# Rework of how the last pair of output chunks is accumulated, evacuated and normalised at the phase boundaries (PE, ACT and DVE schedules)

A Trainium2 kernel in raw Bass, reviewed for correctness before it was run.

## The reference

~~~python
import math
import jax, jax.numpy as jnp
from jax import lax
import numpy as np
D_MODEL = 1024
BATCH = 1
SEQ = 512
DEPTH = 2
N_MIXERS = 2
N_SSM_LAYERS = (DEPTH + 1) // 2
N_ATTN_LAYERS = DEPTH // 2
SSM_EXPAND = 2
D_INNER = SSM_EXPAND * D_MODEL
SSM_HEAD_DIM = 64
SSM_HEADS = D_INNER // SSM_HEAD_DIM
SSM_GROUPS = 8
SSM_STATE = 128
SSM_CONV = 4
SSM_CHUNK = 128
SSM_CONV_DIM = D_INNER + 2 * SSM_GROUPS * SSM_STATE
SSM_IN_DIM = 2 * D_INNER + 2 * SSM_GROUPS * SSM_STATE + SSM_HEADS
ATTN_HEAD_DIM = 64
ATTN_HEADS = D_MODEL // (2 * ATTN_HEAD_DIM)
ATTN_V_DIM = 2 * ATTN_HEAD_DIM
Q_BLOCK = 128
D_FF = 2816
FFN_CONV = 3
RMS_EPS = 1e-6
kernel_name = "hybrid_ssd_diffattn_convffn"
def rmsnorm(x, g):
    xf = x.astype(jnp.float32)
    y = xf * lax.rsqrt(jnp.mean(xf * xf, axis=-1, keepdims=True) + RMS_EPS)
    return (y * g.astype(jnp.float32)).astype(x.dtype)
def causal_dwconv(x, w, b):
    k_w = w.shape[0]
    s = x.shape[1]
    xp = jnp.pad(x, ((0, 0), (k_w - 1, 0), (0, 0)))
    y = xp[:, 0:s] * w[0]
    for k in range(1, k_w):
        y = y + xp[:, k:k + s] * w[k]
    return y + b
def ssd_chunked(xh, dA, Bm, Cm):
    b, s, h, p = xh.shape
    g, n = Bm.shape[2], Bm.shape[3]
    r = h // g
    l = SSM_CHUNK
    c = s // l
    x = xh.reshape(b, c, l, g, r, p)
    A = dA.reshape(b, c, l, g, r).transpose(0, 1, 3, 4, 2)
    Bc = Bm.reshape(b, c, l, g, n)
    Cc = Cm.reshape(b, c, l, g, n)
    A_cs = jnp.cumsum(A, axis=-1)
    causal = jnp.tril(jnp.ones((l, l), dtype=bool))
    seg = A_cs[..., :, None] - A_cs[..., None, :]
    L = jnp.exp(jnp.where(causal, seg, -jnp.inf))
    CB = jnp.einsum('bclgn,bcsgn->bcgls', Cc, Bc)
    y_diag = jnp.einsum('bcgls,bcgrls,bcsgrp->bclgrp', CB, L, x)
    decay = jnp.exp(A_cs[..., -1:] - A_cs)
    states = jnp.einsum('bcsgn,bcgrs,bcsgrp->bcgrpn', Bc, decay, x)
    chunk_decay = jnp.exp(A_cs[..., -1])
    def step(carry, inp):
        st, dec = inp
        return carry * dec[..., None, None] + st, carry
    init = jnp.zeros_like(states[:, 0])
    _, prev = lax.scan(step, init, (states.transpose(1, 0, 2, 3, 4, 5),
                                    chunk_decay.transpose(1, 0, 2, 3)))
    prev = prev.transpose(1, 0, 2, 3, 4, 5)
    y_off = jnp.einsum('bclgn,bcgrpn,bcgrl->bclgrp', Cc, prev, jnp.exp(A_cs))
    return (y_diag + y_off).reshape(b, s, h, p)
def mamba2_mixer(u, w_in, conv_w, conv_b, dt_bias, A_log, D_skip, norm_g, w_out):
    b, s, _ = u.shape
    f32 = jnp.float32
    proj = jnp.einsum('bsd,de->bse', u, w_in)
    z, xBC, dt = jnp.split(proj, [D_INNER, D_INNER + SSM_CONV_DIM], axis=-1)
    xBC = jax.nn.silu(causal_dwconv(xBC, conv_w, conv_b))
    xs, Bm, Cm = jnp.split(xBC, [D_INNER, D_INNER + SSM_GROUPS * SSM_STATE], axis=-1)
    xs = xs.reshape(b, s, SSM_HEADS, SSM_HEAD_DIM).astype(f32)
    Bm = Bm.reshape(b, s, SSM_GROUPS, SSM_STATE).astype(f32)
    Cm = Cm.reshape(b, s, SSM_GROUPS, SSM_STATE).astype(f32)
    dt = jax.nn.softplus(dt.astype(f32) + dt_bias.astype(f32))
    A = -jnp.exp(A_log.astype(f32))
    y = ssd_chunked(xs * dt[..., None], dt * A, Bm, Cm)
    y = y + xs * D_skip.astype(f32)[:, None]
    y = y.reshape(b, s, D_INNER) * jax.nn.silu(z.astype(f32))
    yg = y.reshape(b, s, SSM_GROUPS, D_INNER // SSM_GROUPS)
    yg = yg * lax.rsqrt(jnp.mean(yg * yg, axis=-1, keepdims=True) + RMS_EPS)
    y = yg.reshape(b, s, D_INNER) * norm_g.astype(f32)
    return jnp.einsum('bse,ed->bsd', y.astype(u.dtype), w_out)
def alibi_slopes(h):
    return jnp.exp2(-8.0 * jnp.arange(1, h + 1, dtype=jnp.float32) / h)
def diff_attention(u, w_qkv, lq1, lk1, lq2, lk2, subln_g, w_out, lambda_init):
    b, s, _ = u.shape
    f32 = jnp.float32
    H, dh = ATTN_HEADS, ATTN_HEAD_DIM
    qkv = jnp.einsum('bsd,de->bse', u, w_qkv)
    q, k, v = jnp.split(qkv, 3, axis=-1)
    q = q.reshape(b, s, H, 2, dh)
    k = k.reshape(b, s, H, 2, dh)
    v = v.reshape(b, s, H, ATTN_V_DIM)
    lam = (jnp.exp(jnp.sum(lq1.astype(f32) * lk1.astype(f32)))
           - jnp.exp(jnp.sum(lq2.astype(f32) * lk2.astype(f32))) + lambda_init)
    scale = dh ** -0.5
    slopes = alibi_slopes(H)
    kpos = jnp.arange(s)
    n_blk = s // Q_BLOCK
    def block(i):
        start = i * Q_BLOCK
        qb = lax.dynamic_slice_in_dim(q, start, Q_BLOCK, axis=1)
        sc = jnp.einsum('bqhtd,bkhtd->bhtqk', qb, k).astype(f32) * scale
        qpos = start + jnp.arange(Q_BLOCK)
        dist = (qpos[:, None] - kpos[None, :]).astype(f32)
        bias = -slopes[:, None, None, None] * dist
        sc = jnp.where(dist >= 0, sc + bias, -jnp.inf)
        pr = jax.nn.softmax(sc, axis=-1)
        a = pr[:, :, 0] - lam * pr[:, :, 1]
        return jnp.einsum('bhqk,bkhe->bqhe', a.astype(v.dtype), v)
    out = lax.map(block, jnp.arange(n_blk))
    out = out.transpose(1, 0, 2, 3, 4).reshape(b, s, H, ATTN_V_DIM)
    out = rmsnorm(out, subln_g) * (1.0 - lambda_init)
    return jnp.einsum('bse,ed->bsd', out.reshape(b, s, H * ATTN_V_DIM), w_out)
def conv_ffn(u, w_up, conv_w, conv_b, w_down):
    h = jnp.einsum('bsd,df->bsf', u, w_up)
    h = causal_dwconv(h, conv_w, conv_b)
    gate, up = jnp.split(h, 2, axis=-1)
    return jnp.einsum('bsf,fd->bsd', jax.nn.silu(gate) * up, w_down)
def setup_inputs(seed: int = 0) -> dict:
    key = jax.random.key(seed)
    ks = jax.random.split(key, 24)
    f32 = jnp.float32
    def nrm(k, shape, scale):
        return jax.random.normal(k, shape, f32) * scale
    NS, NA = N_SSM_LAYERS, N_ATTN_LAYERS
    dt0 = jnp.exp(jax.random.uniform(ks[4], (NS, SSM_HEADS), f32, math.log(1e-3), math.log(1e-1)))
    return {
        "x": nrm(ks[0], (BATCH, SEQ, D_MODEL), 1.0),
        "ssm_w_in": nrm(ks[1], (NS, D_MODEL, SSM_IN_DIM), D_MODEL ** -0.5),
        "ssm_conv_w": nrm(ks[2], (NS, SSM_CONV, SSM_CONV_DIM), SSM_CONV ** -0.5),
        "ssm_conv_b": nrm(ks[3], (NS, SSM_CONV_DIM), 0.02),
        "ssm_dt_bias": dt0 + jnp.log(-jnp.expm1(-dt0)),
        "ssm_A_log": jnp.log(jax.random.uniform(ks[5], (NS, SSM_HEADS), f32, 1.0, 16.0)),
        "ssm_D": 1.0 + nrm(ks[6], (NS, SSM_HEADS), 0.1),
        "ssm_norm_g": 1.0 + nrm(ks[7], (NS, D_INNER), 0.1),
        "ssm_w_out": nrm(ks[8], (NS, D_INNER, D_MODEL), D_INNER ** -0.5),
        "attn_w_qkv": nrm(ks[9], (NA, D_MODEL, 3 * D_MODEL), D_MODEL ** -0.5),
        "attn_lambda_q1": nrm(ks[10], (NA, ATTN_HEAD_DIM), 0.1),
        "attn_lambda_k1": nrm(ks[11], (NA, ATTN_HEAD_DIM), 0.1),
        "attn_lambda_q2": nrm(ks[12], (NA, ATTN_HEAD_DIM), 0.1),
        "attn_lambda_k2": nrm(ks[13], (NA, ATTN_HEAD_DIM), 0.1),
        "attn_subln_g": 1.0 + nrm(ks[14], (NA, ATTN_V_DIM), 0.1),
        "attn_w_out": nrm(ks[15], (NA, D_MODEL, D_MODEL), D_MODEL ** -0.5),
        "norm_mix_pre": 1.0 + nrm(ks[16], (DEPTH, D_MODEL), 0.1),
        "norm_mix_post": 1.0 + nrm(ks[17], (DEPTH, D_MODEL), 0.1),
        "norm_ffn_pre": 1.0 + nrm(ks[18], (DEPTH, D_MODEL), 0.1),
        "norm_ffn_post": 1.0 + nrm(ks[19], (DEPTH, D_MODEL), 0.1),
        "ffn_w_up": nrm(ks[20], (DEPTH, D_MODEL, 2 * D_FF), D_MODEL ** -0.5),
        "ffn_conv_w": nrm(ks[21], (DEPTH, FFN_CONV, 2 * D_FF), FFN_CONV ** -0.5),
        "ffn_conv_b": nrm(ks[22], (DEPTH, 2 * D_FF), 0.02),
        "ffn_w_down": nrm(ks[23], (DEPTH, D_FF, D_MODEL), D_FF ** -0.5),
    }
def reference(x, ssm_w_in, ssm_conv_w, ssm_conv_b, ssm_dt_bias, ssm_A_log, ssm_D, ssm_norm_g,
              ssm_w_out, attn_w_qkv, attn_lambda_q1, attn_lambda_k1, attn_lambda_q2,
              attn_lambda_k2, attn_subln_g, attn_w_out, norm_mix_pre, norm_mix_post,
              norm_ffn_pre, norm_ffn_post, ffn_w_up, ffn_conv_w, ffn_conv_b, ffn_w_down):
    for i in range(DEPTH):
        j = i // N_MIXERS
        hn = rmsnorm(x, norm_mix_pre[i])
        if i % N_MIXERS == 0:
            m = mamba2_mixer(hn, ssm_w_in[j], ssm_conv_w[j], ssm_conv_b[j], ssm_dt_bias[j],
                             ssm_A_log[j], ssm_D[j], ssm_norm_g[j], ssm_w_out[j])
        else:
            lambda_init = 0.8 - 0.6 * math.exp(-0.3 * i)
            m = diff_attention(hn, attn_w_qkv[j], attn_lambda_q1[j], attn_lambda_k1[j],
                               attn_lambda_q2[j], attn_lambda_k2[j], attn_subln_g[j],
                               attn_w_out[j], lambda_init)
        x = x + rmsnorm(m, norm_mix_post[i])
        hn = rmsnorm(x, norm_ffn_pre[i])
        f = conv_ffn(hn, ffn_w_up[i], ffn_conv_w[i], ffn_conv_b[i], ffn_w_down[i])
        x = x + rmsnorm(f, norm_ffn_post[i])
    return x
_drawn_inputs = setup_inputs
def setup_inputs(seed=0):
    import zlib
    import numpy as np
    out = dict(_drawn_inputs(seed))
    spreads = {}
    factors = {}
    for name, (base, spread) in spreads.items():
        noise = np.random.default_rng([zlib.crc32(name.encode()), seed]).standard_normal(out[name].shape)
        drawn = base * np.exp(spread * noise) if base else spread * noise
        out[name] = __import__('jax').numpy.asarray(drawn.astype(out[name].dtype))
    for name, factor in factors.items():
        out[name] = (out[name] * factor).astype(out[name].dtype)
    return out
~~~

## The kernel before

This version passed the check below.

Parts that the change does not touch are left out, as marked.

~~~python
import math
from contextlib import ExitStack, contextmanager
import numpy as np
import concourse.bass as bass
from concourse import mybir
F32 = mybir.dt.float32
F32R = mybir.dt.float32r
ALU = mybir.AluOpType
ACT = mybir.ActivationFunctionType
AX = mybir.AxisListType
P = 128
S = 512
NB = S // P
D = 1024
KC = D // P
DI = 2 * D
YC = DI // P
NG, HG, HD = 8, 4, 64
HS = NG * HG
SSM_T, FFN_T = 4, 3
NH, DH = 8, 64
DFF = 2816
FC = DFF // P
HU = FC // 2
UW = HU * P
EPS = 1e-6
QUAD = 32
LAMBDA_INIT = 0.8 - 0.6 * math.exp(-0.3 * 1)
MASKED = -1e30
NORM0 = 0
SSM0 = NORM0 + 8 * KC
SSMW = 4 * (SSM_T + 1) + 4
FFN0 = SSM0 + NG * SSMW
FFNW = 2 * (FFN_T + 1)
SUBLN = FFN0 + 2 * FC * FFNW
DTB = SUBLN + 1
ALOG = DTB + 1
NPAR = ALOG + 1
class Phase:
    def __init__(self, units, chunks, width, kind, prev):
        self.units, self.chunks, self.width, self.kind, self.prev = units, chunks, width, kind, prev
        self.U0 = prev.U0 + prev.units if prev else 0
# ... lines 43 to 73 left out
def trunk(nc, x_in, w_mix, w_sout, w_up0, w_dn0, w_qkv, w_aout, w_up1, w_dn1, params, lam_in, out):
    ctx = ExitStack()
    with ctx:
        MIX, SOUT, UP0, DN0, QKV, AOUT, UP1, DN1 = PH = phases()
        dram_of = dict(zip(PH, (w_mix, w_sout, w_up0, w_dn0, w_qkv, w_aout, w_up1, w_dn1)))
        def sb(name, shape, dt=F32, scope=ctx):
            return scope.enter_context(nc.sbuf_tensor(name, shape, dt))
        def sem(name):
            return ctx.enter_context(nc.semaphore(name))
# ... lines 83 to 190 left out
        bank = [ctx.enter_context(nc.psum_tensor(f"bank{i}", [P, S], F32)) for i in range(2)]
        b_norm = ctx.enter_context(nc.psum_tensor("b_norm", [P, S], F32))
        b_x = ctx.enter_context(nc.psum_tensor("b_x", [P, 2, S], F32))
        b_cb = ctx.enter_context(nc.psum_tensor("b_cb", [P, S], F32))
        b_y = ctx.enter_context(nc.psum_tensor("b_y", [P, 2, S], F32))
        scores_in = (b_x, b_y)
        b_tr, b_pv = b_cb, b_norm
        scratch = nc.dram_tensor("scratch", [2, HS, S], F32).ap()
        par_in, lam_in_s, x_in_s = sem("par_in"), sem("lam_in_s"), [sem(f"x_in{m}") for m in range(KC)]
        raw_in, first_in = [sem("raw_in0"), sem("raw_in1")], [sem(f"first_in{j}") for j in range(4)]
        own_in = sem("own_in")
        acs_out, ecs_out, acs_in, ecs_in = sem("acs_out"), sem("ecs_out"), sem("acs_in"), sem("ecs_in")
        y_sent = sem("y_sent")
        hi_made, lo_made, unit_done = sem("hi_made"), sem("lo_made"), sem("unit_done")
        evac = {"in": sem("evac_in"), "out": sem("evac_out")}
        dve_done = sem("dve_done")
        consts = sem("consts")
        sq_ready, sq_added = sem("sq_ready"), sem("sq_added")
        part_done, part_squared, part_summed = sem("part_done"), sem("part_squared"), sem("part_summed")
        pre_squared, pre_added = sem("pre_squared"), sem("pre_added")
        part_added, part_added_pool = sem("part_added"), sem("part_added_pool")
        stat_ready, root_ready, root_turned, rcol_ready, bc_ready = (
            sem("stat_ready"), sem("root_ready"), sem("root_turned"), sem("rcol_ready"), sem("bc_ready"))
        rpre_copied = sem("rpre_copied")
        scaled, x_new = sem("scaled"), sem("x_new")
        hnhi_ready, hnlo_ready = sem("hnhi_ready"), sem("hnlo_ready")
        conv_ready = sem("conv_ready")
        dtv_ready, dtv_back, dt_ready, dt_back = (
            sem("dtv_ready"), sem("dtv_back"), sem("dt_ready"), sem("dt_back"))
        dt_in, dt_exp, al_exp, acs_ready, ecs_ready = (
            sem("dt_in"), sem("dt_exp"), sem("al_exp"), sem("acs_ready"), sem("ecs_ready"))
        dtr_ready, tok_ready, tot_ready, dec_in, dec_exp = (
            sem("dtr_ready"), sem("tok_ready"), sem("tot_ready"), sem("dec_in"), sem("dec_exp"))
        silu_ready = sem("silu_ready")
        trb_ready, trx_ready, cb_ready, st_ready, y_ready = (
            sem("trb_ready"), sem("trx_ready"), sem("cb_ready"), sem("st_ready"), sem("y_ready"))
        btok_ready, skip_ready, col_ready, seg_ready, seg_exp = (
            sem("btok_ready"), sem("skip_ready"), sem("col_ready"), sem("seg_ready"), sem("seg_exp"))
        xw_ready, cbm_ready, prev_ready, m_ready, cs_ready = (
            sem("xw_ready"), sem("cbm_ready"), sem("prev_ready"), sem("m_ready"), sem("cs_ready"))
# ... lines 231 to 243 left out
        N_CONST = 19
        MIX_CHAIN = 4 * (SSM_T - 1) + 6
        ATT_CHAIN = 2 * (4 * 3)
# ... lines 247 to 259 left out
        WIDE = (UP0, QKV, UP1)
        def slot_of(ph, j):
            return (ph.U0 + j) % 2
        def halves_of(ph, j, first=False):
            if first and ph in WIDE and j < 4:
                own = ((ax_hi, ax_lo), (ay_hi, ay_lo)) if ph is QKV else ((fx_hi, fx_lo), (fy_hi, fy_lo))
# ... lines 266 to 272 left out
            return w_hi[:, slot, 0:ph.width], w_lo[:, slot, 0:ph.width]
        def acc_of(ph, j):
            return bank[(ph.Q0 + j) % 2]
        def first_acc(ph, j):
            return (b_x if j >= 2 else b_y)[:, j % 2, :] if ph in WIDE else acc_of(ph, j)
        def aout_acc(j):
            return b_x[:, j - 2, :] if j in (2, 3) else acc_of(AOUT, j)
        def up_acc(ph, j, first=False):
            if first:
                return first_acc(ph, j)
            return b_x[:, j % 2, :] if j % 4 >= 2 else acc_of(ph, j)
        def raw_of(ph, j, first=False):
            if first and ph is MIX and j == 2:
                return own_raw[:]
            return first_raw[:, j, :] if first and ph in WIDE else raw[:, slot_of(ph, j), 0:ph.width]
        def raw_landed(eng, ph, j, rep):
            if ph in WIDE and isinstance(j, int) and j < 4:
                eng.wait_ge(first_in[j], 16 * (WIDE.index(ph) + 1))
                return
            if ph is MIX and isinstance(j, int) and j == 2:
# ... lines 293 to 296 left out
            if slot == 0 and not (ph is MIX and isinstance(j, int) and j < 2):
                apart += 1
            eng.wait_ge(raw_in[slot], 8 * (ph.U0 + j) + (16 - 8 * slot) - 16 * apart)
        def load_unit(sp, ph, j, rep):
            if ph in WIDE and isinstance(j, int) and j < 4:
                sp.wait_ge(unit_done, ph.prev.U0 + 2)
                sp.dma_start(first_raw[:, j, :], dram_of[ph][j]).then_inc(first_in[j], 16)
                return
# ... lines 305 to 310 left out
            elif not (isinstance(j, int) and ph.U0 + j < 2):
                sp.wait_ge(lo_made, ph.U0 + j - 1)
            sp.dma_start(raw[:, slot, 0:ph.width], dram_of[ph][j]).then_inc(raw_in[slot], 16)
        def made_at(ph, j):
# ... lines 315 to 320 left out
        def split_hi(act, ph, j, rep):
# ... lines 322 to 325 left out
            if ph is AOUT and first and j in (2, 3):
                act.wait_ge(unit_done, QKV.U0 + 4)
            elif ph is AOUT and first and j in (4, 5):
                act.wait_ge(unit_done, U - 3)
            elif first and ph in WIDE and j < 4:
                act.wait_ge(unit_done, ph.U0 - (2 if j == 3 else 3))
            elif first and ph in WIDE and j in (4, 5):
                act.wait_ge(unit_done, U - 5)
            elif ph is MIX and first and j in (3, 4):
                act.wait_ge(unit_done, 2)
            elif own:
                act.wait_ge(unit_done, MIX.U0 + 3)
            elif not (isinstance(j, int) and U < 3):
                act.wait_ge(unit_done, U - 1)
            nc.scalar.activation(halves_of(ph, j if own else rep, own or first and j < 4)[0], raw_of(ph, rep, first and j < 4),
                                 ACT.Copy).then_inc(hi_made, 1)
        def split_lo(pool, ph, j, rep):
            hi, lo = halves_of(ph, rep, ph is AOUT and isinstance(j, int))
            pool.wait_ge(hi_made, ph.U0 + j + 1)
            nc.gpsimd.tensor_tensor(lo, raw[:, slot_of(ph, rep), 0:ph.width], hi.bitcast(F32),
                                    ALU.subtract).then_inc(lo_made, 1)
# ... lines 347 to 360 left out
        def wait_bank(pe, ph, j):
            pv = ph.prev
            if ph in (DN0, DN1) and isinstance(j, int) and j < 2:
                pe.wait_ge(evac["in"], pv.before["in"] + pv.chunks - 3 + j)
            elif ph is QKV and isinstance(j, int) and j in (4, 5):
                pe.wait_ge(evac["out"], pv.before["out"] + pv.chunks - 5 + j)
            elif isinstance(j, int) and j < 2:
                if pv is not None:
                    pe.wait_ge(evac[pv.kind], pv.before[pv.kind] + pv.chunks - 1 + j)
            else:
                pe.wait_ge(evac[ph.kind], ph.before[ph.kind] + j - 1)
        def wait_up_bank(pe, ph, j):
            pv = ph.prev
            if isinstance(j, int) and j in (4, 5):
                pe.wait_ge(evac["out"], pv.before["out"] + pv.chunks - 5 + j)
            else:
                pe.wait_ge(evac["in"], ph.before["in"] + j - 3)
        def product(acc, slot, c, hi, lo, first, last, weights=None):
            wh, wl = weights or (w_hi[:, slot, :], w_lo[:, slot, :])
            wh, wl = wh[:, c * P:(c + 1) * P], wl[:, c * P:(c + 1) * P]
# ... lines 381 to 383 left out
        def in_unit(pe, ph, j, rep, turn=None):
            pe.wait_ge(lo_made, ph.U0 + j + 1)
            if ph in (UP0, UP1):
                wait_up_bank(pe, ph, j)
# ... lines 388 to 428 left out
        def add_square(pool, name, m, rep):
# ... lines 430 to 435 left out
            if isinstance(m, int) and m == 0:
                nc.gpsimd.tensor_copy(ssq[:], sq[:, 0, :]).then_inc(sq_added, 1)
            else:
                nc.gpsimd.tensor_tensor(ssq[:], ssq[:], sq[:, rep % 2, :], ALU.add).then_inc(sq_added, 1)
        def warm_up(pe):
            for _ in range(10):
                nc.tensor.matmul(b_cb[:, 0:P], ident[:], ident[:], start=True, stop=True)
        def mix_acc(j):
            return {2: b_y[:, 0, :], 5: b_y[:, 0, :], 6: b_y[:, 1, :]}.get(j) if j in (2, 5, 6) else acc_of(MIX, j)[:]
        def first_unit(pe, j, mid={}):
            pe.wait_ge(lo_made, j + 1)
            if j in (3, 5, 7):
                pe.wait_ge(evac["in"], {3: 2, 5: 3, 7: 4}[j])
            for c in range(KC):
                last = product(mix_acc(j), slot_of(MIX, j), c, hn_hi[:, c, :], hn_lo[:, c, :], c == 0, c == KC - 1,
                               halves_of(MIX, j, True))
                if c in mid:
                    mid[c]()
            last.then_inc(unit_done, 1)
        GAINS = {0: (None, (0, 0)), 1: ((0, 1), (0, 2)), 2: ((0, 3), (1, 0)), 3: ((1, 1), (1, 2)), 4: ((1, 3), None)}
        END = KC // 2 - 1
        PARTS_POOL = (0, 2, 4, 5, 6)
        def tokens(t):
            return slice(t * S // 2, (t + 1) * S // 2)
        def blocks(t):
            return range(t * NB // 2, (t + 1) * NB // 2)
        def hn_no(b, t, m):
            return KC * (2 * b - 1 + t if b else 0) + m + 1
        def x_no(b, t, m):
            return KC * (2 * (b - 1) + t) + m + 1
        def part_acc(ph, t, s):
            return acc_of(ph, s)[:, tokens(1)] if t else b_x[:, s, tokens(0)]
        def part_norm(t):
            return b_cb if t else b_norm
        def part_stat(pe, b, t):
            pe.wait_ge(part_summed, 2 * (b - 1) + t + 1)
            for k in blocks(t):
                nc.tensor.matmul(part_norm(t)[:, k:k + 1], ssq[:, k * P:(k + 1) * P], mean_rows[:, 0, 0:1],
                                 start=k == blocks(t)[0], stop=False)
            pe.wait_ge(part_squared, 4 * (b - 1) + 2 * t + 2)
            for k in blocks(t):
                last = nc.tensor.matmul(part_norm(t)[:, k:k + 1], sq[:, 1, k * P:(k + 1) * P], mean_rows[:, 0, 0:1],
                                        start=False, stop=k == blocks(t)[-1])
            last.then_inc(stat_ready, 1)
        def part_bcast(pe, b, t):
            pe.wait_ge(rcol_ready, norm_no[f"post{b}"] + t + 1)
            for k in blocks(t):
                last = nc.tensor.transpose(part_norm(t)[:, k * P:(k + 1) * P],
                                           rcol[:, k:k + 1].to_broadcast([P, P]), ident[:])
            last.then_inc(bc_ready, 1)
        def pair_pe(pe, ph, b, hi, lo, tiles):
            k0 = 0
            pe.wait_ge(evac["out"], ph.before["out"] + 4)
            pe.wait_ge(evac["in"], ph.before["in"])
            if ph is not AOUT:
                k0 = tiles
                for s in range(2):
                    u = ph.units - 4 + s
                    pe.wait_ge(lo_made, made_at(ph, u))
                    wait_bank(pe, ph, 2 * END + s)
                    for c in range(tiles):
                        for t in range(2):
                            last = product(part_acc(ph, t, s), slot_of(ph, u), c, hi[:, c, tokens(t)],
                                           lo[:, c, tokens(t)], c == 0, False)
                    last.then_inc(unit_done, 1)
            for t in range(2):
                for s in range(2):
                    u = ph.units - 2 + s
                    if t == 0:
                        pe.wait_ge(lo_made, made_at(ph, u))
                    elif ph is AOUT:
                        wait_bank(pe, ph, 2 * END + s)
                    for c in range(tiles):
                        k = k0 + c
                        last = product(part_acc(ph, t, s), slot_of(ph, u), c, hi[:, k, tokens(t)], lo[:, k, tokens(t)],
                                       k == 0, c == tiles - 1)
                        if t and s == 0 and c == 2:
                            pe.wait_ge(rpre_copied, b)
                            part_stat(pe, b, 0)
                        if t and s == 0 and c == 5:
                            part_bcast(pe, b, 0)
                    last.then_inc(unit_done if t else part_done, 1)
        def boundary_pe(pe, b, nxt=None):
            if nxt is None:
                part_stat(pe, b, 1)
                part_bcast(pe, b, 1)
                return
            if nxt in WIDE:
                wide_start(pe, b, nxt)
                return
            warm_up(pe)
            def chunk(j, c):
                pe.wait_ge(hnlo_ready, c + 1)
                return product(acc_of(nxt, j), slot_of(nxt, j), c, hn_hi[:, c, :], hn_lo[:, c, :],
                               c == 0, c == KC - 1)
            for j in range(2):
                pe.wait_ge(lo_made, nxt.U0 + j + 1)
                for c in range(2):
                    chunk(j, c)
            for c in range(2, KC):
                for j in range(2):
                    last = chunk(j, c)
                    if c == KC - 1:
                        last.then_inc(unit_done, 1)
            pe.wait_ge(sq_added, KC - 1)
            norm_stat(ssq, 0)
            first_unit(pe, 2, {1: lambda: root_turn(pe, norm_no["pre0"]), 3: lambda: norm_bcast(pe, norm_no["pre0"])})
        def wide_start(pe, b, nxt):
            def chunk(t, j, c):
                pe.wait_ge(hnlo_ready, hn_no(b, t, c))
                return product(first_acc(nxt, j)[:, tokens(t)], 0, c, hn_hi[:, c, tokens(t)], hn_lo[:, c, tokens(t)],
                               t == 0 and c == 0, t == 1 and c == KC - 1, halves_of(nxt, j, True))
            pe.wait_ge(lo_made, nxt.U0 + 4)
            for c in range(KC):
                for j in range(4):
                    chunk(0, j, c)
                if c == 0:
                    part_stat(pe, b, 1)
                if c == 5:
                    part_bcast(pe, b, 1)
            for c in range(KC - 2):
                for j in range(4):
                    chunk(1, j, c)
            for n, j in enumerate((2, 3, 0, 1)):
                for c in (KC - 2, KC - 1):
                    last = chunk(1, j, c)
                last.then_inc(unit_done, 1)
                if n == 1:
                    pe.wait_ge(pre_added, 2 * (KC - 1) * b)
                    norm_stat(ssq, 0)
                if n == 2:
                    root_turn(pe, norm_no[f"pre{b}"])
            norm_bcast(pe, norm_no[f"pre{b}"])
        def boundary_act(act, b, nxt=None):
            if b == 0:
                for m in range(KC):
                    act.wait_ge(x_in_s[m], 16)
                    nc.scalar.activation(hn_hi[:, m, :], x[:, m, :], ACT.Copy,
                                         scale=gain(*GAINS[b][1], m)).then_inc(hnhi_ready, 1)
                    nc.scalar.activation(sq_all[:, m, :], x[:, m, :], ACT.Square).then_inc(sq_ready, 1)
                    if m == 1:
                        split_hi(act, nxt, 1, 1)
                split_hi(act, nxt, 2, 2)
                split_hi(act, nxt, 3, 3)
                norm_root(act, norm_no["pre0"])
                act.wait_ge(bc_ready, norm_no["pre0"] + 1)
                nc.scalar.activation(r_pre[:], b_norm[:], ACT.Copy).then_inc(rpre_copied, 1)
                split_hi(act, nxt, 4, 4)
                return
            ph = PH[2 * b - 1]
            def take(t, s):
                if t:
                    act.wait_ge(unit_done, ph.U0 + ph.units - 1 + s)
                else:
                    act.wait_ge(part_done, 2 * (b - 1) + s + 1)
                    act.wait_ge(sq_added, added0[f"post{b}"] + KC - 3 + s)
                nc.scalar.activation(sq[:, s, tokens(t)], part_acc(ph, t, s), ACT.Square).then_inc(part_squared, 1)
                ins = nc.scalar.activation(mbuf[:, 2 * END + s, tokens(t)], part_acc(ph, t, s), ACT.Copy)
                if t:
                    ins.then_inc(evac["out"], 1)
            def part_root(t):
                act.wait_ge(stat_ready, norm_no[f"post{b}"] + t + 1)
                cells = slice(blocks(t)[0], blocks(t)[-1] + 1)
                nc.scalar.activation(root[:, cells], part_norm(t)[:, cells], ACT.Sqrt,
                                     bias=eps[:]).then_inc(root_ready, 1)
            def chunk(t, m):
                act.wait_ge(x_new, x_no(b, t, m))
                nc.scalar.activation(hn_hi[:, m, tokens(t)], x[:, m, tokens(t)], ACT.Copy,
                                     scale=gain(*GAINS[b][1], m)).then_inc(hnhi_ready, 1)
                if m < 2:
                    act.wait_ge(stat_ready, norm_no[f"post{b}"] + t + 1)
                else:
                    act.wait_ge(pre_added, (KC - 1) * (2 * (b - 1) + t) + max(m - 2, 1))
                nc.scalar.activation(sq[:, m % 2, tokens(t)], x[:, m, tokens(t)], ACT.Square).then_inc(pre_squared, 1)
            take(0, 0)
            take(0, 1)
            part_root(0)
            take(1, 0)
            if nxt is None:
                take(1, 1)
                part_root(1)
                return
            chunk(0, 0)
            chunk(0, 1)
            take(1, 1)
            chunk(0, 2)
            part_root(1)
            for m in range(3, KC):
                chunk(0, m)
            split_hi(act, nxt, 4, 4)
            for m in range(KC):
                chunk(1, m)
            norm_root(act, norm_no[f"pre{b}"])
            act.wait_ge(bc_ready, norm_no[f"pre{b}"] + 1)
            nc.scalar.activation(r_pre[:], b_norm[:], ACT.Copy).then_inc(rpre_copied, 1)
        def boundary_pool(pool, b, nxt=None):
            if b:
                pool.wait_ge(sq_added, added0[f"post{b}"] + KC - 2)
                for t in range(2):
                    pool.wait_ge(part_squared, 4 * (b - 1) + 2 * t + 1)
                    nc.gpsimd.tensor_tensor(ssq[:, tokens(t)], ssq[:, tokens(t)], sq[:, 0, tokens(t)],
                                            ALU.add).then_inc(part_summed, 1)
            if nxt is not None:
                pool.wait_ge(lo_made, nxt.U0 + (5 if nxt in WIDE else 3))
                return
            for m in PARTS_POOL:
                pool.wait_ge(scaled, PARTS_POOL.index(m) + 1)
                nc.gpsimd.tensor_tensor(x[:, m, tokens(1)], x[:, m, tokens(1)], mbuf[:, m, tokens(1)],
                                        ALU.add).then_inc(part_added_pool, 1)
        def part_diag(dve, b, t):
            n = norm_no[f"post{b}"]
            dve.wait_ge(root_ready, n + t + 1)
            if t == 0:
                dve.wait_ge(rcol_ready, n)
                dve.wait_ge(bc_ready, n)
            cells = slice(blocks(t)[0], blocks(t)[-1] + 1)
            nc.vector.reciprocal(rcol[:, cells], root[:, cells]).then_inc(rcol_ready, 1)
        def boundary_dve(dve, b, nxt=None):
            if b == 0:
                for m in range(KC):
                    dve.wait_ge(hnhi_ready, m + 1)
                    nc.vector.scalar_tensor_tensor(hn_lo[:, m, :], x[:, m, :], gain(*GAINS[b][1], m),
                                                   hn_hi[:, m, :].bitcast(F32), ALU.mult, ALU.subtract
                                                   ).then_inc(hnlo_ready, 1)
                    if m == 1:
                        split_lo_dve(dve, nxt, 1)
                    if m:
                        dve.wait_ge(sq_ready, m + 1)
                        if m > 1:
                            dve.wait_ge(sq_added, m - 1)
                        nc.vector.tensor_tensor(ssq[:], sq_all[:, 0, :] if m == 1 else ssq[:], sq_all[:, m, :],
                                                ALU.add).then_inc(sq_added, 1)
                split_lo_dve(dve, nxt, 2)
                norm_col(dve, "pre0")
                split_lo_dve(dve, nxt, 3)
                dve.wait_ge(rpre_copied, b + 1)
                return
            def lo(t, m):
                dve.wait_ge(hnhi_ready, hn_no(b, t, m))
                nc.vector.scalar_tensor_tensor(hn_lo[:, m, tokens(t)], x[:, m, tokens(t)], gain(*GAINS[b][1], m),
                                               hn_hi[:, m, tokens(t)].bitcast(F32), ALU.mult, ALU.subtract
                                               ).then_inc(hnlo_ready, 1)
            def new_x(t, m):
# ... lines 679 to 681 left out
                nc.vector.tensor_tensor(x[:, m, tokens(t)], x[:, m, tokens(t)], mbuf[:, m, tokens(t)],
                                        ALU.add).then_inc(x_new, 1)
            def sum_square(t, m):
                dve.wait_ge(pre_squared, KC * (2 * (b - 1) + t) + m + 1)
                if m > 1:
                    dve.wait_ge(pre_added, (KC - 1) * (2 * (b - 1) + t) + m - 1)
                nc.vector.tensor_tensor(ssq[:, tokens(t)], sq[:, 0, tokens(t)] if m == 1 else ssq[:, tokens(t)],
                                        sq[:, m % 2, tokens(t)], ALU.add).then_inc(pre_added, 1)
            part_diag(dve, b, 0)
            if nxt is None:
                end_dve(dve, b)
                return
            for t in range(2):
                dve.wait_ge(bc_ready, norm_no[f"post{b}"] + t + 1)
                new_x(t, 0)
                new_x(t, 1)
                for m in range(KC):
                    lo(t, m)
                    if m:
                        sum_square(t, m)
                    if m + 2 < KC:
                        new_x(t, m + 2)
                    if t == 0 and m == 4:
                        part_diag(dve, b, 1)
            split_lo_dve(dve, nxt, 4)
            norm_col(dve, f"pre{b}")
            dve.wait_ge(rpre_copied, b + 1)
        def end_dve(dve, b):
            for t in range(2):
                if t:
                    part_diag(dve, b, t)
                dve.wait_ge(bc_ready, norm_no[f"post{b}"] + t + 1)
                made = {}
                def part_of(m):
                    return b_y[:, m // 4, tokens(m // 2 % 2)] if t and m not in PARTS_POOL else mbuf[:, m, tokens(t)]
                def scale(m):
                    ins = nc.vector.scalar_tensor_tensor(part_of(m), mbuf[:, m, tokens(t)], gain(*GAINS[b][0], m),
                                                         part_norm(t)[:, tokens(t)], ALU.mult, ALU.mult)
                    if t and m in PARTS_POOL:
                        ins.then_inc(scaled, 1)
                    else:
                        ch(ins)
                        made[m] = ch.value()
                def add(m):
                    dve.wait_ge(dve_done, made[m])
                    nc.vector.tensor_tensor(x[:, m, tokens(t)], x[:, m, tokens(t)], part_of(m),
                                            ALU.add).then_inc(part_added, 1)
                for steps in (((0, 1), (2, 3), (4, 5), (6, 7)) if t == 0 else ((0, 2, 1), (4, 3), (5, 6, 7))):
                    for m in steps:
                        scale(m)
                    for m in steps:
                        if not (t and m in PARTS_POOL):
                            add(m)
        def out_halves_pe(pe, ph, i, hi, lo, tiles, ready=None, mid=None):
            for q in range(4):
                half, s = divmod(q, 2)
                pe.wait_ge(lo_made, ph.U0 + 4 * i + q + 1)
                if half == 0:
                    wait_bank(pe, ph, 2 * i + s)
                for c in range(tiles):
                    k = half * tiles + c
                    if ready is not None and s == 0:
                        ready(k)
# ... lines 745 to 751 left out
        def sout_start(pe):
            def part(u, ks):
                m = u % 4
                for k in ks:
                    pe.wait_ge(ylo_ready, Y_ORDER.index(k) + 1)
                    last = product(sout_acc(m), slot_of(SOUT, u), k % KC, y_hi[:, k, :], y_lo[:, k, :],
                                   k == Y_ORDER[0], k == YC - 1, halves_of(SOUT, u, True))
                return last
            def begin(u):
                pe.wait_ge(lo_made, SOUT.U0 + u + 1)
            first, rest, end = Y_ORDER[:KC], range(KC, YC - 2), range(YC - 2, YC)
            begin(0)
# ... lines 764 to 792 left out
        def out_chunk_act(act, ph, m, rep, b, units_before):
            act.wait_ge(unit_done, ph.U0 + units_before)
            if ph is SOUT and isinstance(m, int) and m < 4:
                acc = sout_acc(m)
# ... lines 797 to 800 left out
            square(act, f"post{b}", m, rep, acc[:]).then_inc(sq_ready, 1)
            nc.scalar.activation(mbuf[:, m, :], acc[:], ACT.Copy).then_inc(evac["out"], 1)
        def out_halves(eng, ph, i, split, chunk):
            if not (ph in (DN0, DN1) and isinstance(i, int) and i == 0):
                ahead(split, eng, ph, 4 * i + 2, 2)
# ... lines 806 to 810 left out
        def first_units(split, eng, ph, js):
            k = PH.index(ph) + 1
            if k < len(PH):
                for j in js:
                    split(eng, PH[k], j, j)
        def out_phase(eng, ph, split, chunk):
            if ph is AOUT:
                ahead(split, eng, AOUT, 4, 4)
# ... lines 819 to 853 left out
        def out_phase_dve(dve, ph, b, nxt=None, first=2):
            dve.wait_ge(lo_made, ph.U0 + first)
            if first % 2:
                split_lo_dve(dve, ph, first)
# ... lines 858 to 864 left out
            boundary_dve(dve, b, nxt)
        def take_unit(dve, ph, j, rep, ug, taps, n_conv, first=False):
            dve.wait_ge(unit_done, ph.U0 + j + (3 if first and j < 2 else 1))
            if not (isinstance(n_conv, int) and n_conv == 0):
                dve.wait_ge(conv_ready, n_conv)
# ... lines 870 to 873 left out
            nc.vector.tensor_tensor(ug[:, taps - 1:taps - 1 + S], acc[:], r_pre[:],
                                    ALU.mult).then_inc(evac["in"], 1)
        def conv(dve, ph, j, rep, ug, taps, wcol, dst, n_conv, mid=None, first=False, taken=False):
            if not taken:
                take_unit(dve, ph, j, rep, ug, taps, n_conv, first)
            dve.wait_ge(evac["in"], ph.before["in"] + j + 1)
            ch(nc.vector.tensor_scalar(dst, ug[:, taps - 1:taps - 1 + S], col(wcol + taps - 1), col(wcol + taps),
                                       ALU.mult, ALU.add))
# ... lines 882 to 904 left out
        def states_pe(pe, g):
# ... lines 906 to 910 left out
            last.then_inc(st_ready, 1)
        def turn_pe(pe, g, first=False, norm=None):
            pe.wait_ge(silu_ready, 6 * g + 4)
            if not first:
# ... lines 915 to 930 left out
            if first:
                pe.wait_ge(evac["in"], 6)
            else:
                pe.wait_ge(y_gated, 2 * g)
# ... lines 935 to 937 left out
        def first_mix_pe(pe):
# ... lines 939 to 960 left out
            first_unit(pe, 7, {4: lambda: turn_pe(pe, 0, True)})
        def mix_pe(pe, g, begun=False):
            if not begun:
                in_unit(pe, MIX, 1 + 6 * g, 1)
# ... lines 965 to 974 left out
            norm_bcast(pe, norm_no["group"] + g - 1)
        def segments(act, g, first=False, heads=range(HG)):
            act.wait_ge(col_ready, g + 1)
            act.wait_ge(acs_in, 16 * g + 16)
# ... lines 979 to 986 left out
        def squares_act(act, g):
            for jj in range(2):
                act.wait_ge(y_gated, 2 * g - 1 + jj)
                nc.scalar.activation(yt[:, jj, :], y_at(2 * g - 2 + jj), ACT.Square).then_inc(ysq_ready, 1)
        def take_btok(act, g, first=False):
            act.wait_ge(trb_ready, g + 1)
            if not first:
                act.wait_ge(st_ready, g)
            nc.scalar.activation(btok[:].rearrange("p c n -> p (c n)"), b_y[:, 0, :], ACT.Copy).then_inc(btok_ready, 1)
        def mix_act(act, g, first=False, last=False):
            def silu(dst, src):
                nc.scalar.activation(dst, src, ACT.Silu).then_inc(silu_ready, 1)
# ... lines 999 to 1057 left out
            for jj in range(2):
                act.wait_ge(evac["in"], 6 * g + 6 + jj)
                silu(zs[:, jj, :], zs[:, jj, :])
            if not first:
# ... lines 1062 to 1064 left out
        def add_y_squares(pool, g):
            pool.wait_ge(ysq_ready, 2 * g)
            nc.gpsimd.tensor_tensor(yt[:, 0, :], yt[:, 0, :], yt[:, 1, :], ALU.add).then_inc(ysq_added, 1)
        def scale_c(eng, g):
            eng.wait_ge(silu_ready, 6 * g + 4)
# ... lines 1070 to 1076 left out
        def mix_conv(dve, g, c, first):
            def mid():
                if c == 3:
                    dve.wait_ge(ysq_ready, 2 * g)
                    nc.vector.tensor_tensor(yt[:, 0, :], yt[:, 0, :], yt[:, 1, :], ALU.add).then_inc(ysq_added, 1)
                ahead(split_lo_dve, dve, MIX, 3 + 6 * g + c, 3 + c)
            if not (first and c == 0):
# ... lines 1084 to 1105 left out
        def dt_dve(dve):
# ... lines 1107 to 1124 left out
            nc.vector.scalar_tensor_tensor(dt_tok[:].rearrange("p c h -> p (c h)"), t_p[:], 2.0, t_v[:],
                                           ALU.mult, ALU.add).then_inc(dt_ready, 1)
        def acs_dve(dve):
            dve.wait_ge(al_exp, 1)
# ... lines 1129 to 1151 left out
        def decay_dve(dve, g):
            dve.wait_ge(seg_exp, g)
            dve.wait_ge(cbm_ready, g)
            nc.vector.tensor_tensor(m_t[:], m_t[:], cbm[:].unsqueeze(1).to_broadcast([P, HG, S]),
                                    ALU.mult).then_inc(m_ready, 1)
        def mix_dve(dve, g, first=False, last=False):
            if not first:
                dve.wait_ge(seg_ready, g)
# ... lines 1160 to 1191 left out
            dve.wait_ge(unit_done, 6 * g + 6)
            nc.vector.tensor_tensor(zs[:, 0, :], mix_acc(5) if first else acc_of(MIX, 5)[:], r_pre[:], ALU.mult).then_inc(evac["in"], 1)
            if first:
                dve.wait_ge(tot_ready, 1)
                nc.vector.tensor_tensor(wdec[:].rearrange("p c h -> p (c h)"), b_cb[:, 0:NB * HS],
                                        nacs[:].rearrange("p c h -> p (c h)"), ALU.add).then_inc(dec_in, 1)
            if last:
                y_split_dve(dve, range(4))
            dve.wait_ge(unit_done, 6 * g + 7)
            nc.vector.tensor_tensor(zs[:, 1, :], mix_acc(6) if first else acc_of(MIX, 6)[:], r_pre[:], ALU.mult).then_inc(evac["in"], 1)
            dve.wait_ge(trx_ready, g + 1)
            if not first:
# ... lines 1204 to 1232 left out
        Y_ORDER = (4, 5, 6, 7, 0, 1, 2, 3) + tuple(range(YC // 2, YC))
# ... lines 1234 to 1821 left out
def kernel(**inputs):
# ... lines 1823 to 1850 left out
    args = [nc.dram_tensor(k, v.shape, F32, kind="ExternalInput").ap() for k, v in arrays.items()]
    out = nc.dram_tensor("out", (P, KC, S), F32, kind="ExternalOutput").ap()
# ... lines 1853 to 1856 left out
~~~

## The change

For SOUT, DN0 and DN1 the first-half units of the last two output chunks now run as full 512-column products into the phase's own banks, instead of two 256-column products each. The second half finishes tokens(0) in the same bank and builds tokens(1) in `b_x`. ACT saves the first-half sum of tokens(1) into `mbuf`, and a new DVE step, `join`, adds the `b_x` part to it and signals `evac["out"]`. `wide_start` is reordered so that the next phase touches `b_x` only once both joins are done; AOUT keeps its old scheme.

~~~diff
--- before.py
+++ after.py
@@ -211,8 +211,9 @@
         part_added, part_added_pool = sem("part_added"), sem("part_added_pool")
         stat_ready, root_ready, root_turned, rcol_ready, bc_ready = (
             sem("stat_ready"), sem("root_ready"), sem("root_turned"), sem("rcol_ready"), sem("bc_ready"))
         rpre_copied = sem("rpre_copied")
+        kept = sem("kept")
         scaled, x_new = sem("scaled"), sem("x_new")
         hnhi_ready, hnlo_ready = sem("hnhi_ready"), sem("hnlo_ready")
         conv_ready = sem("conv_ready")
         dtv_ready, dtv_back, dt_ready, dt_back = (
@@ -453,8 +454,9 @@
                     mid[c]()
             last.then_inc(unit_done, 1)
         GAINS = {0: (None, (0, 0)), 1: ((0, 1), (0, 2)), 2: ((0, 3), (1, 0)), 3: ((1, 1), (1, 2)), 4: ((1, 3), None)}
         END = KC // 2 - 1
+        KEEPS = (1, 2, 4)
         PARTS_POOL = (0, 2, 4, 5, 6)
         def tokens(t):
             return slice(t * S // 2, (t + 1) * S // 2)
         def blocks(t):
@@ -463,9 +465,10 @@
             return KC * (2 * b - 1 + t if b else 0) + m + 1
         def x_no(b, t, m):
             return KC * (2 * (b - 1) + t) + m + 1
         def part_acc(ph, t, s):
-            return acc_of(ph, s)[:, tokens(1)] if t else b_x[:, s, tokens(0)]
+            own = t if ph is AOUT else not t
+            return acc_of(ph, s)[:, tokens(t)] if own else b_x[:, s, tokens(t)]
         def part_norm(t):
             return b_cb if t else b_norm
         def part_stat(pe, b, t):
             pe.wait_ge(part_summed, 2 * (b - 1) + t + 1)
@@ -493,11 +496,9 @@
                     u = ph.units - 4 + s
                     pe.wait_ge(lo_made, made_at(ph, u))
                     wait_bank(pe, ph, 2 * END + s)
                     for c in range(tiles):
-                        for t in range(2):
-                            last = product(part_acc(ph, t, s), slot_of(ph, u), c, hi[:, c, tokens(t)],
-                                           lo[:, c, tokens(t)], c == 0, False)
+                        last = product(acc_of(ph, s), slot_of(ph, u), c, hi[:, c, :], lo[:, c, :], c == 0, False)
                     last.then_inc(unit_done, 1)
             for t in range(2):
                 for s in range(2):
                     u = ph.units - 2 + s
@@ -507,9 +508,9 @@
                         wait_bank(pe, ph, 2 * END + s)
                     for c in range(tiles):
                         k = k0 + c
                         last = product(part_acc(ph, t, s), slot_of(ph, u), c, hi[:, k, tokens(t)], lo[:, k, tokens(t)],
-                                       k == 0, c == tiles - 1)
+                                       c == 0 and (t == 1 or ph is AOUT), c == tiles - 1)
                         if t and s == 0 and c == 2:
                             pe.wait_ge(rpre_copied, b)
                             part_stat(pe, b, 0)
                         if t and s == 0 and c == 5:
@@ -545,13 +546,19 @@
                 pe.wait_ge(hnlo_ready, hn_no(b, t, c))
                 return product(first_acc(nxt, j)[:, tokens(t)], 0, c, hn_hi[:, c, tokens(t)], hn_lo[:, c, tokens(t)],
                                t == 0 and c == 0, t == 1 and c == KC - 1, halves_of(nxt, j, True))
             pe.wait_ge(lo_made, nxt.U0 + 4)
-            for c in range(KC):
+            for c in range(2):
+                for j in range(2):
+                    chunk(0, j, c)
+            part_stat(pe, b, 1)
+            pe.wait_ge(evac["out"], nxt.before["out"])
+            for c in range(2):
+                for j in (2, 3):
+                    chunk(0, j, c)
+            for c in range(2, KC):
                 for j in range(4):
                     chunk(0, j, c)
-                if c == 0:
-                    part_stat(pe, b, 1)
                 if c == 5:
                     part_bcast(pe, b, 1)
             for c in range(KC - 2):
                 for j in range(4):
@@ -588,8 +595,13 @@
                     act.wait_ge(unit_done, ph.U0 + ph.units - 1 + s)
                 else:
                     act.wait_ge(part_done, 2 * (b - 1) + s + 1)
                     act.wait_ge(sq_added, added0[f"post{b}"] + KC - 3 + s)
+                if t and ph is not AOUT:
+                    act.wait_ge(evac["out"], ph.before["out"] + KC - 1 + s)
+                    nc.scalar.activation(sq[:, s, tokens(t)], mbuf[:, 2 * END + s, tokens(t)],
+                                         ACT.Square).then_inc(part_squared, 1)
+                    return
                 nc.scalar.activation(sq[:, s, tokens(t)], part_acc(ph, t, s), ACT.Square).then_inc(part_squared, 1)
                 ins = nc.scalar.activation(mbuf[:, 2 * END + s, tokens(t)], part_acc(ph, t, s), ACT.Copy)
                 if t:
                     ins.then_inc(evac["out"], 1)
@@ -609,8 +621,12 @@
                 nc.scalar.activation(sq[:, m % 2, tokens(t)], x[:, m, tokens(t)], ACT.Square).then_inc(pre_squared, 1)
             take(0, 0)
             take(0, 1)
             part_root(0)
+            if ph is not AOUT:
+                for s in range(2):
+                    nc.scalar.activation(mbuf[:, 2 * END + s, tokens(1)], acc_of(ph, s)[:, tokens(1)],
+                                         ACT.Copy).then_inc(kept, 1)
             take(1, 0)
             if nxt is None:
                 take(1, 1)
                 part_root(1)
@@ -649,8 +665,16 @@
                 dve.wait_ge(rcol_ready, n)
                 dve.wait_ge(bc_ready, n)
             cells = slice(blocks(t)[0], blocks(t)[-1] + 1)
             nc.vector.reciprocal(rcol[:, cells], root[:, cells]).then_inc(rcol_ready, 1)
+        def join(dve, b, s):
+            ph = PH[2 * b - 1]
+            if ph is AOUT:
+                return
+            dve.wait_ge(unit_done, ph.U0 + ph.units - 1 + s)
+            dve.wait_ge(kept, 2 * KEEPS.index(b) + s + 1)
+            nc.vector.tensor_tensor(mbuf[:, 2 * END + s, tokens(1)], mbuf[:, 2 * END + s, tokens(1)],
+                                    b_x[:, s, tokens(1)], ALU.add).then_inc(evac["out"], 1)
         def boundary_dve(dve, b, nxt=None):
             if b == 0:
                 for m in range(KC):
                     dve.wait_ge(hnhi_ready, m + 1)
@@ -694,14 +718,18 @@
             for t in range(2):
                 dve.wait_ge(bc_ready, norm_no[f"post{b}"] + t + 1)
                 new_x(t, 0)
                 new_x(t, 1)
+                if t == 0:
+                    join(dve, b, 0)
                 for m in range(KC):
                     lo(t, m)
                     if m:
                         sum_square(t, m)
                     if m + 2 < KC:
                         new_x(t, m + 2)
+                    if t == 0 and m == 2:
+                        join(dve, b, 1)
                     if t == 0 and m == 4:
                         part_diag(dve, b, 1)
             split_lo_dve(dve, nxt, 4)
             norm_col(dve, f"pre{b}")
@@ -725,9 +753,12 @@
                 def add(m):
                     dve.wait_ge(dve_done, made[m])
                     nc.vector.tensor_tensor(x[:, m, tokens(t)], x[:, m, tokens(t)], part_of(m),
                                             ALU.add).then_inc(part_added, 1)
-                for steps in (((0, 1), (2, 3), (4, 5), (6, 7)) if t == 0 else ((0, 2, 1), (4, 3), (5, 6, 7))):
+                for n, steps in enumerate(((0, 1), (2, 3), (4, 5), (6, 7)) if t == 0 else
+                                          ((0, 2, 1), (4, 3), (5, 6, 7))):
+                    if t == 0 and n in (1, 3):
+                        join(dve, b, n // 2)
                     for m in steps:
                         scale(m)
                     for m in steps:
                         if not (t and m in PARTS_POOL):
~~~

## The check

The check is the build for the chip, then a run in the instruction-level simulator with its race detector on. The run must end, and the outputs must be finite and agree with the reference within bounds. The ways it can end:

A. it passes
B. a data race: two accesses to the same memory (SBUF, PSUM or DRAM) that nothing orders, a PSUM bank conflict among them
C. a semaphore race: a wait that different increments can meet, or an increment or clear that is not ordered with a wait and can change what the wait sees
D. deadlock or hang: instructions wait on each other for ever, whether the build finds the cycle, the simulator stops, or the run times out
E. NaN or inf turns up in an output or on the way
F. wrong values: finite, but they differ from the reference by more than the check allows
G. a read of memory that was never written or still holds another tile's data, or an access out of bounds
H. the build refuses the kernel: no space, an operand or instruction that the hardware rules do not allow, or a check of the builder such as low-precision accumulation
I. the chip stops the program with an error

## The review, before the run

**PSUM accumulation.** For a non-AOUT phase, `product(acc_of(ph, s), ..., c == 0, False)` starts the whole bank. The t=0 products then pass start=False and add to tokens(0). The t=1 products start fresh in `b_x[:, s, tokens(1)]`. First-half tokens(1) stay in the bank and second-half tokens(1) go to `b_x`, so their sum is right. AOUT resolves to the same addresses and start flags as before. Safe.

**Bank conflicts.** ACT reads `acc_of(ph, s)` after `part_done`, while PE has moved on to the other bank or to `b_x`. `join` reads `b_x[:, s]` after `unit_done >= U0 + units - 1 + s`, when PE is on the other `b_x` bank, on `b_y` or on `b_cb`. `wide_start` holds j = 2, 3 behind `pe.wait_ge(evac["out"], nxt.before["out"])`, so `b_x` is not restarted before both joins. Safe.

**`mbuf[:, 6+s, tokens(1)]`.** ACT writes it (`kept`), DVE adds in place after `kept >= 2*KEEPS.index(b)+s+1`, and ACT squares it after `evac["out"]`. Values from the previous boundary were consumed before ACT passed its `x_new` waits. Safe.

**`evac["out"]` with two incrementing engines.** ACT gives six increments for chunks 0..5. DVE gives the seventh and eighth, each behind `kept`, which ACT raises after its six. Every threshold has one possible history. Safe.

**`kept`.** Two increments at each of b = 1, 2, 4, matching `KEEPS`. Safe.

**Wait order between ACT and DVE.** This deserves the least trust. The old `take(1, s)` depended only on PE; now it waits for a DVE instruction, so the two in-order streams must interleave correctly. At b = 1 (SOUT, next UP0), ACT runs:

1. `take(0,0)`, `take(0,1)`, `part_root(0)`, two `kept` copies
2. `take(1,0)`, which waits `evac["out"] >= before+7` (join 0)
3. `chunk(0,0)`, `chunk(0,1)`
4. `take(1,1)`, which waits `evac["out"] >= before+8` (join 1)
5. `chunk(0,2)`

DVE runs:

1. `part_diag(0)`, `new_x(0,0)`, `new_x(0,1)`, `join(dve, b, 0)`
2. m=0: `lo(0,0)`, `new_x(0,2)`
3. m=1: `lo(0,1)`, `sum_square(0,1)`, `new_x(0,3)`
4. m=2: `lo(0,2)`, `sum_square(0,2)`, `new_x(0,4)`, and only then `join(dve, b, 1)`

`lo(0,2)` begins with `dve.wait_ge(hnhi_ready, hn_no(b, t, m))`. With b=1, t=0, m=2 that is 8·1+2+1 = 11. Boundary 0 gave 8 increments, and `chunk(0,0)` and `chunk(0,1)` bring the count to 10. The eleventh comes from `chunk(0,2)`, which ACT issues after `take(1,1)`. `take(1,1)` waits for the eighth `evac["out"]` of the phase. Six come from chunks 0..5 and the seventh from join 0; the only source of the eighth is join 1, which sits behind `lo(0,2)`.

So DVE waits at `hnhi_ready >= 11` for ACT, and ACT waits at `evac["out"] >= before+8` for DVE. `sum_square(0,2)` would block in the same way, since `pre_squared` for m=2 also comes from `chunk(0,2)`. PE offers no way out: its `part_stat(pe, b, 1)` needs the fourth `part_squared`, which is `take(1,1)` itself. A join placed after m=1 would need only `chunk(0,1)` and would break the cycle; the code says `m == 2`. Boundary 2 (DN0 to QKV) has the same order.

Join 0 is well placed: it precedes `lo(0,0)`, and ACT needs nothing later from DVE to reach it. Boundary 4 is also fine, because with `nxt is None` ACT issues no `chunk`, and the joins in `end_dve` depend only on PE and `kept`. Boundary 3 skips `join`, and its takes wait on PE.

**Numerics, shapes, dtypes.** One fp32 addition moves from PSUM to DVE. `join` takes a single PSUM input, and all its operands are [P, 256] fp32. Nothing before the stall looks like a race or an unwritten read.

Chances: A 2, B 2, C 1, D 92, E 0, F 1, G 1, H 1, I 0.

Forecast: D

## The result

The version deadlocked.

~~~text
DeadlockException: Deadlock detected!
simulate(): machine quiescent with 26 timeline(s) still parked — deadlock:
  core 0 I-1102: parked on SemWait { wait: SyncWait { sync_type: semaphore, id: 126, ant_name: Some("evac_out"), wait_mode: sem_ge_imm, wait_value: Some(8), wait_reg: None }, receive_overhead_ns: 8 }
  core 0 I-1104: parked on DeviceAcquire { device: Engine { engine: Activation, component: WAIT_STAGE }, role: OTHER, parts: DeviceParts { mask: 65535, mode: 0 } }
  core 0 I-1106: parked on DeviceAcquire { device: Engine { engine: Activation, component: WAIT_STAGE }, role: OTHER, parts: DeviceParts { mask: 65535, mode: 0 } }
  core 0 I-1108: parked on DeviceAcquire { device: Engine { engine: Activation, component: WAIT_STAGE }, role: OTHER, parts: DeviceParts { mask: 65535, mode: 0 } }
  core 0 I-1110: parked on DeviceAcquire { device: Engine { engine: Activation, component: WAIT_STAGE }, role: OTHER, parts: DeviceParts { mask: 65535, mode: 0 } }
  core 0 I-1112: parked on DeviceAcquire { device: Engine { engine: Activation, component: WAIT_STAGE }, role: OTHER, parts: DeviceParts { mask: 65535, mode: 0 } }
  core 0 I-1114: parked on DeviceAcquire { device: Engine { engine: Activation, component: WAIT_STAGE }, role: OTHER, parts: DeviceParts { mask: 65535, mode: 0 } }
  core 0 I-1116: parked on DeviceAcquire { device: Engine { engine: Activation, component: WAIT_STAGE }, role: OTHER, parts: DeviceParts { mask: 65535, mode: 0 } }
  core 0 I-1118: parked on DeviceAcquire { device: Engine { engine: Activation, component: WAIT_STAGE }, role: OTHER, parts: DeviceParts { mask: 65535, mode: 0 } }
  core 0 I-1126: parked on DeviceAcquire { device: Engine { engine: Activation, component: ISSUE_QUEUE }, role: OTHER, parts: DeviceParts { mask: 65535, mode: 0 } }
  core 0 I-3067: parked on SemWait { wait: SyncWait { sync_type: semaphore, id: 147, ant_name: Some("hnhi_ready"), wait_mode: sem_ge_imm, wait_value: Some(11), wait_reg: None }, receive_overhead_ns: 7 }
  core 0 I-3069: parked on DeviceAcquire { device: Engine { engine: DVE, component: WAIT_STAGE }, role: OTHER, parts: DeviceParts { mask: 65535, mode: 0 } }
  core 0 I-477: parked on SemWait { wait: SyncWait { sync_type: semaphore, id: 123, ant_name: Some("lo_made"), wait_mode: sem_ge_imm, wait_value: Some(70), wait_reg: None }, receive_overhead_ns: 8 }
  core 0 I-6241: parked on DeviceAcquire { device: Engine { engine: PE, component: WAIT_STAGE }, role: OTHER, parts: DeviceParts { mask: 65535, mode: 0 } }
  c
~~~

## The repair

A later version passed the same check. Against the failing version:

~~~diff
--- before.py
+++ after.py
@@ -721,19 +721,19 @@
                 new_x(t, 1)
                 if t == 0:
                     join(dve, b, 0)
                 for m in range(KC):
                     lo(t, m)
                     if m:
                         sum_square(t, m)
                     if m + 2 < KC:
                         new_x(t, m + 2)
-                    if t == 0 and m == 2:
+                    if t == 0 and m == 1:
                         join(dve, b, 1)
                     if t == 0 and m == 4:
                         part_diag(dve, b, 1)
             split_lo_dve(dve, nxt, 4)
             norm_col(dve, f"pre{b}")
             dve.wait_ge(rpre_copied, b + 1)
         def end_dve(dve, b):
             for t in range(2):
                 if t:
~~~

## Why

**The lines.** The change made ACT's `take(1, s)` for SOUT, DN0 and DN1 wait on a DVE instruction. `take` gained `act.wait_ge(evac["out"], ph.before["out"] + KC - 1 + s)`. The increments for the last two chunks moved from ACT to DVE's `join`. The second join was placed too late in the DVE stream: `if t == 0 and m == 2: join(dve, b, 1)`, after `lo(0, 2)` and `sum_square(0, 2)` of that trip.

**Code order at boundary 1 (SOUT to UP0).**

- ACT: `chunk(0, 0)`, `chunk(0, 1)`, `take(1, 1)`, `chunk(0, 2)`.
- DVE, trip m = 2 of t = 0: `lo(0, 2)`, `sum_square(0, 2)`, `new_x(0, 4)`, `join(dve, b, 1)`.

On ACT the waiter `take(1, 1)` stands before `chunk(0, 2)`, which DVE needs. On DVE the waiter `lo(0, 2)` stands before `join(dve, b, 1)`, which ACT needs.

**The arithmetic against the message.**

- `lo(0, 2)` waits for `hn_no(1, 0, 2)` = 8·(2·1−1+0)+2+1 = 11. Boundary 0 raised `hnhi_ready` 8 times, and `chunk(0, 0)` and `chunk(0, 1)` bring it to 10. The eleventh increment is in `chunk(0, 2)`. The message shows `hnhi_ready` with `wait_value: Some(11)`, and a further instruction held in the DVE wait stage.
- `take(1, 1)` waits for `before + 8 − 1 + 1`. With no "out" phase ahead of SOUT, `before` is 0 and the value is 8. That agrees with the parked wait on `evac_out` for `Some(8)` and with the instructions piled up behind the Activation wait stage. Join 0 is ahead of the stall and brings the count to 7; only join 1 raises it to 8.

So ACT waits for DVE's join 1, and DVE waits for ACT's `chunk(0, 2)`.

PE cannot break the cycle. `part_stat(pe, b, 1)` needs `part_squared >= 4`, and the fourth increment is in `take(1, 1)` itself.

**The repair.** The one changed line is `m == 2` to `m == 1`. Join 1 now follows `lo(0, 1)`, `sum_square(0, 1)` and `new_x(0, 3)`, whose printed waits on ACT's boundary chunks are met by `chunk(0, 0)` and `chunk(0, 1)`, both ahead of `take(1, 1)` (three lines of `new_x` are left out).

Join 1's own waits, `unit_done` and `kept`, come from PE and from ACT copies issued before `take(1, 0)`, so `evac["out"]` reaches 8 and `take(1, 1)` runs. `chunk(0, 2)` then needs `x_new` 3, given by `new_x(0, 2)` in trip m = 0, and `pre_added >= max(0, 1)` = 1, given by `sum_square(0, 1)`. Both are earlier in the DVE stream.

This is a cure: no wait is weakened and no increment is added. The consumer and producer orders now agree, and the repaired version passed the check.

The new PE order in `wide_start`, the PSUM placement in `part_acc`, the `kept` semaphore and the joins in `end_dve` are unchanged by the repair, so they are not the cause.

**Not settled.** The message is cut off, and no line of it identifies PE's parked head. The wait on `lo_made` for 70 names no engine, and the lines that would place it are partly left out. Boundary 2 has the same order: `hn_no(2, 0, 2)` = 27 against 8 + 16 + 2 = 26 increments. It would have stalled too, but the failing run stops first (not run).

## On a chip

The kernel would hang on a chip as well. The Trainium skill's page "TensorE: Matmul & The Clock Gate" describes the ScalarE and VectorE queues as strictly FIFO, and "Debugging Trainium Hangs" lists an unsatisfiable set of semaphore waits as a cause of kernel hangs; that the cycle exists rests on the code order. No chip run is shown.

## The review in hindsight

The review was right, and it named the exact pair of waits that the tool printed. The deciding step was to write the ACT and DVE streams out side by side at b = 1 and count: "With b=1, t=0, m=2 that is 8·1+2+1 = 11", against ten increments available before `take(1, 1)`. It then found that the eighth `evac["out"]` had only one source, join 1, behind `lo(0, 2)`.

It also closed the escape through PE, with `part_stat` needing the fourth `part_squared`. It said that a join after m=1 would break the cycle, which is the line the repair changed. The run bears out its acquittal of join 0, since ACT got past `take(1, 0)` to the wait for 8. No real flaw shows in the review.

## What to carry to other kernels

When a change makes one in-order engine wait for work that has moved to another, list both instruction streams side by side. For each new wait, check that everything ahead of the producer in its own stream can finish without anything that the waiter issues after that wait, needed directly or through a third engine. Do it with the real semaphore values of every loop trip up to the producer, because a join placed one loop trip too late can close a cycle even though the total counts of increments and waits match.
